# A change to a kernel

A Trainium2 kernel in raw Bass. Each change is traced through the code before it is run; then its result is given, and at the end why.

## The inputs

From the reference program:

~~~python
D_MODEL = 2048
BATCH = 1
SEQ = 256
DEPTH = 2
GRID_W = 64
CTX_LEN = 256
HD = 64
H_A = 8
D_A = H_A * HD
H_B = 12
HKV_B = 4
D_B = H_B * HD
KV_B = HKV_B * HD
H_C = 6
NOPE_C = 128
ROPE_DIM = 64
QK_C = NOPE_C + ROPE_DIM
V_C = 128
D_C = H_C * V_C
Q_LORA = 768
KV_LORA = 512
D_MIX = D_A + D_B + D_C
N_IN = 3 * D_A + D_B + 2 * KV_B + Q_LORA + KV_LORA + ROPE_DIM + D_MIX
NA_ROWS = 8
NA_COLS = 16
SW_WINDOW = 128
SW_BLOCK = 128
Q_BLOCK = 128
ROPE_BASE = 10000.0
ADA_SCALE = 0.5
EPS = 1e-6
NEG_INF = -1e30
DEPTH_2 = 1
N_META = 16
POOL_WIDTH = D_MODEL
POOL_WINDOWS = (2, 4, 8, 16)
N_POOL_GROUPS = len(POOL_WINDOWS)
POOL_GROUP = POOL_WIDTH // N_POOL_GROUPS
CONV_WIDTH = D_MODEL
CONV_K = 3
N_BRANCHES = 2
FFN_HIDDEN = ((8 * D_MODEL // 3 + 255) // 256) * 256
IN_PROJ_WIDTH = POOL_WIDTH + 3 * CONV_WIDTH + N_BRANCHES * D_MODEL
_drawn_inputs = setup_inputs
def setup_inputs(seed=0):
    out = dict(first_inputs(seed))
    for name, value in second_inputs(seed + 1).items():
        if name != "x":
            out[name + "_2"] = value
    return out
def setup_inputs(seed=0):
    import zlib
    import numpy as np
    out = dict(_drawn_inputs(seed))
    spreads = {}
    factors = {'norm_w': 8.0,
     'b_ada': 8.0,
     'qn_a': 8.0,
     'kn_a': 8.0,
     'rpb_a': 8.0,
     'qn_b': 8.0,
     'kn_b': 8.0,
     'sink_b': 8.0,
     'qa_norm': 8.0,
     'kva_norm': 8.0,
     'w_qb': 3.327,
     'qn_c': 8.0,
     'kn_c': 8.0,
     'norm_mix_g_2': 2.993,
     'b_gate_2': 8.0,
     'pool_scale_2': 47.021,
     'norm_ffn_g_2': 20.173,
     'norm_final_g_2': 7.772}
    for name, (base, spread) in spreads.items():
        noise = np.random.default_rng([zlib.crc32(name.encode()), seed]).standard_normal(out[name].shape)
        drawn = base * np.exp(spread * noise) if base else spread * noise
        out[name] = __import__('jax').numpy.asarray(drawn.astype(out[name].dtype))
    for name, factor in factors.items():
        out[name] = (out[name] * factor).astype(out[name].dtype)
    return out
~~~

## The kernel

This version passes the check below. Parts that the changes do not touch are left out, as marked.

~~~python
import concourse.bass as bass
import numpy as np
from concourse import mybir
F32 = mybir.dt.float32
F32R = mybir.dt.float32r
ALU = mybir.AluOpType
ACT = mybir.ActivationFunctionType
AXX = mybir.AxisListType.X
P = 128
D = 2048
DT = D // P
L = 256
DEPTH = 2
HD = 64
H_A, H_B, H_C = 8, 12, 6
NOPE, ROPE = 128, 64
QK_C = NOPE + ROPE
Q_LORA, KV_LORA = 768, 512
GRID_W, NA_COLS, NA_ROWS = 64, 16, 8
SW = 128
META = 16
N2 = META + L
FFN = 5632
FT = FFN // P
WINDOWS = (2, 4, 8, 16)
EPS = 1e-6
NEG = -1e30
BIG = 3e38
CH = 1024
RAW = 4
# ... lines 31 to 37 stand in the diff
UNITS = (("B", 0), ("B", 1), ("C", 0), ("B", 2), ("B", 3), ("C", 1), ("B", 4), ("B", 5), ("A", 0), ("C", 2), ("A", 1),
         ("A", 2), ("A", 3))
def rows_of(kind, tile):
    return {"A": [tile], "B": [4 + tile], "C": [10 + 2 * tile, 11 + 2 * tile]}[kind]
Y_ORDER = [y for unit in UNITS for y in rows_of(*unit)]
def table(fields):
    at, out = 0, {}
    for name, n in fields:
        out[name] = (at, at + n)
# ... lines 47 to 53 stand in the diff
    ("qa_norm", 2 * 6), ("kva_norm", 2 * 4), ("qn_n", 2), ("qn_r", 2), ("kn_n", 2), ("kn_r", 2),
    ("sink", 2 * H_B), ("cond", 2 * DT), ("norm_mix", DT), ("b_gate", 2 * DT),
    ("pool_scale", DT), ("conv_w", 3 * DT), ("norm_ffn", DT), ("norm_final", DT)])
class Sig:
    known = False
    def __init__(self, nc, name, step=1):
        self.sem, self.step, self.n, self.table = nc.alloc_semaphore(name), step, 0, {}
    def up(self, *keys):
        self.n += self.step
        for k in keys:
            self.table[k if isinstance(k, tuple) else (k,)] = self.n
        return self.sem, self.step
    def at(self, *key):
        return self.sem, self.table[key] if Sig.known else 0
    def last(self):
        return self.sem, self.n
class Quiet:
    def then_inc(self, sem, step):
        return self
    def wait_ge(self, sem, n):
        return self
# ... lines 75 to 78 left out
class Group:
    def __init__(self, kind, layer, index, kt, width, cols, n, x, pieces, source, ready=None):
        self.kind, self.layer, self.index, self.kt, self.width, self.cols = kind, layer, index, kt, width, cols
        self.n, self.x, self.pieces, self.source, self.ready = n, x, pieces, source, ready
        self.kpc = CH // width
        self.nch = -(-kt // self.kpc)
        self.base = self.before = self.after = self.id = None
X_KINDS = ("ckv", "cq0", "cq1", "kvb", "qb", "ka", "qa", "va", "wqb", "wkvb")
def cols_of(a, n, step=HD):
    return [(c, c + step) for c in range(a, a + n, step)]
def layer_groups(l):
    qa, ka, va = 0, 512, 1024
    qb, kb, vb = 1536, 2304, 2560
    cq, ckv, kpe, z = 2816, 3584, 4096, 4160
# ... lines 93 to 100 left out
    for kind, cols, tt in (("ckv", cols_of(ckv, 512), tk), ("cq0", cols_of(cq, 512), tq),
                           ("cq1", cols_of(cq + 512, 256) + hb[8:], tq),
                           ("kvb", cols_of(kb, 256) + cols_of(vb, 256), tk), ("qb", hb[:8], tq),
                           ("ka", cols_of(ka, 512), tk), ("qa", cols_of(qa, 512), tq),
                           ("va", cols_of(va, 512), tk)):
# ... lines 106 to 109 left out
    for i in range(3):
        second.append(Group("wkvb", l, i, 4, 512, cols_of(512 * i, 512), 512, "ckv", tk + 2, "w_kvb",
                            "ckv" if i == 0 else None))
    for i in range(4):
        third.append(Group("wout", l, i, DT, 512, [(512 * i, 512 * i + 512)], nq, "y", 4, "w_out",
                           "y" if i == 0 else None))
    return first, second, third
def tail_groups():
    def span(a):
# ... lines 119 to 131 stand in the diff
        mix.append(Group("gbr", None, j, DT, 512, span(5 * D + 512 * j), L, "latent", 1, "w_in_2"))
        mix.append(Group("mix", None, j, DT, 512, span(512 * j), L, "conv", 4, "conv_out_w_2",
                         "conv" if j == 0 else None))
    for j in range(4):
        mix.append(Group("wo", None, j, DT, 512, span(512 * j), L, "mixed", 4, "w_o_2", "mixed" if j == 0 else None))
    for g in range(FT // 2):
        ffn.append(Group("ffn", None, g, DT, 512, [(256 * g, 256 * g + 256), (FFN + 256 * g, FFN + 256 * g + 256)], L,
                         "hn", 2, "w_gate_up_2", "hn_ffn" if g == 0 else None))
# ... lines 140 to 144 left out
        self.kind, self.tile = UNITS[unit]
# ... lines 146 to 157 left out
class Plan:
# ... lines 159 to 161 left out
        self.queue, self.at, self.left = [], 0, {}
    def add(self, *step):
        self.steps.append(step)
# ... lines 165 to 180 left out
    def chunks(self, groups, made_before=0):
# ... lines 182 to 185 left out
        for g, after in zip(groups, groups[1:] + [None]):
# ... lines 187 to 190 left out
            for c in range(g.nch):
                if g.ready in ("h", "hn_mix", "hn_ffn", "cq", "y"):
                    upto = min(g.kt, 2 * c + 4)
# ... lines 194 to 197 left out
                    self.add("make_kv", g.layer, 3 * (g.index - 1) + c)
                while len(self.splits) < g.m0 + c + 1 + LEAD and self.at < len(self.queue):
                    self.split()
# ... lines 201 to 206 stand in the diff
                done = upto
                yield c
            self.pending = [(g, p) for p in range(g.pieces)]
# ... lines 210 to 219 left out
def make_plan():
    pl = Plan()
    every = []
    layers = [layer_groups(l) for l in range(DEPTH)]
    mix, ffn = tail_groups()
# ... lines 225 to 251 left out
    for l, (first, second, third) in enumerate(layers):
# ... lines 253 to 258 left out
        pl.left[l] = pl.owner
        pl.turn, pl.owner = 0, {0: None, 4: None}
# ... lines 261 to 274 left out
            pl.add("att", l, slots, s)
            next(chunks)
        pl.add("attended", l, slots)
# ... lines 278 to 292 stand in the diff
    pl = make_plan()
    S = {}
    def sig(name, step=1):
        S[name] = Sig(nc, name, step)
        return S[name]
    raw_in = [sig(f"raw_in{i}", 16) for i in range(RAW)]
    hi, lo, used, ada_used = sig("hi"), sig("lo"), sig("used"), sig("ada_used")
    a_ev, v_ev, p_ev, e_ev = sig("a_ev"), sig("v_ev"), sig("p_ev"), sig("e_ev")
    scored, turned, valued = sig("scored"), sig("turned"), sig("valued")
    maxed, normed, v_copied, a_copied, exped = (sig(n) for n in ("maxed", "normed", "v_copied", "a_copied", "exped"))
    y_made = sig("y_made")
    param_in, const_in, x_in, meta_in, rope_in = (
        sig(n, 16) for n in ("param_in", "const_in", "x_in", "meta_in", "rope_in"))
    xo_in = {a: sig(f"xo_in{a}", 16) for a in (0, 6, 12)}
# ... lines 307 to 313 stand in the diff
    def region(nbytes):
        at = place[0]
        place[0] += (nbytes + 31) // 32 * 32
        assert place[0] <= nc.sbuf_usable_end, (place[0], nc.sbuf_usable_end)
        return at
    def sb(name, shape, dt, at):
        return nc.alloc_sbuf_tensor_at("sb_" + name, list(shape), dt, offset=at)
# ... lines 321 to 334 left out
    raw = own("raw", [P, RAW, CH])
    whi = own("whi", [P, RING, CH], F32R)
# ... lines 337 to 342 left out
    HL = sb("lo", [P, DT, 512], F32R, block + HB)
# ... lines 344 to 347 left out
    T = sb("T", [P, 32, 512], F32, t_at)
# ... lines 349 to 351 left out
    VC = sb("vc", [P, 4, 768], F32, block + 6 * TB)
    KP = sb("kp", [P, 4, HD], F32, t_at + 32 * TB)
    s_at = t_at + 32 * TB + 1024
    SC = sb("scr", [P, 12, 512], F32, s_at)
# ... lines 356 to 360 left out
    NB = DT * N2 * 4
# ... lines 362 to 368 left out
    FL = sb("ffn_lo", [P, FT, N2], F32R, block + FT * N2 * 4)
    hn_at = block + 2 * FT * N2 * 4
    NH = sb("hn_hi", [P, DT, N2], F32R, hn_at)
    NL = sb("hn_lo", [P, DT, N2], F32R, hn_at + NB)
    t3_at = hn_at + 2 * NB
    res_at = block + 153600 - NB
    assert t3_at + 4 * N2 * 4 <= res_at and block + 5 * NB + 4 * (N2 + 2) * 4 <= hn_at
    RES = sb("res", [P, DT, N2], F32, res_at)
# ... lines 377 to 382 stand in the diff
        a, b = CONST[name]
        return const[0:rows, a:b]
    def Pm(name, i, n=1):
        a = PARAM[name][0] + i
        return param[:, a:a + n]
    ident = C("ident")
# ... lines 389 to 412 left out
    def parts(g, k):
        if g.x in ("h", "y"):
            return HH[:, k, 0:g.n], HL[:, k, 0:g.n]
        if g.x == "cq":
            return cq_parts(k)
# ... lines 418 to 425 stand in the diff
        return a[:, k, 0:g.n], b[:, k, 0:g.n]
    def p_of(t, h):
        if t.s % 3 < 2:
            return PB[:, t.s % 3, h, 0:t.nk]
        return whi_f[:, idle_split[t.layer] % RING, 512 * h:512 * h + t.nk]
    idle_split = [next(g.m0 + LEAD for g in pl.groups if g.kind == "wout" and g.layer == l) for l in range(DEPTH)]
# ... lines 432 to 442 left out
    drains = {"z": "a", "kpe": "a", "ckv": "av", "cq0": "av", "cq1": "av", "kvb": "av", "qb": "av", "ka": "av",
# ... lines 444 to 467 left out
    def sync_engine(SP):
        SP.dma_start(param[:, :], d["param"]).then_inc(*param_in.up("in"))
        for n, what in enumerate(pl.loads):
            s = n % RAW
            if n >= RAW:
                was = pl.loads[n - RAW]
                if was[0] == "ada":
                    SP.wait_ge(*ada_used.at(was[1], was[2]))
                else:
                    SP.wait_ge(*lo.at(was[0].id, was[1]))
            width = CH
            if what[0] != "ada":
# ... lines 480 to 488 stand in the diff
            if g == 0 and c == 0:
                PE.wait_ge(*a_ev.at("cond"))
            if c == 0 and g in ada_opens:
# ... lines 492 to 494 left out
            for j in range(2):
                k = 2 * c + j
                t = 32 * (k % 4)
                mm = PE.matmul(PS[t:t + 32, ada_bank(g), :], cond[:, k, :], raw[:, n % RAW, 512 * j:512 * j + 512],
                               start=k < 4, stop=k >= 12, tile_position=(0, t))
            mm.then_inc(*ada_used.up((g, c)))
        def ada_turn(g):
            PE.wait_ge(*a_ev.at("arow", g))
            for m in range(4):
                mm = PE.matmul(PS[:, ada_bank(g), 2 * m:2 * m + 2], arow_of(g)[:, m * P:(m + 1) * P], C("sum4"),
                               start=True, stop=True)
            mm.then_inc(*e_ev.up(("ada", g)))
        def mean(tag, buf, first, last, *keys):
            n, bank = squares_of(tag)[2:4]
            for t, a, w in token_tiles(n):
                mm = PE.matmul(PS[0:w, bank, t:t + 1], buf[:, a:a + w], C("mean"), start=first and t == 0, stop=last,
                               skip_group_check=True)
            mm.then_inc(*e_ev.up(*keys))
        def rstd_rows(tag):
            n, bank = squares_of(tag)[2:4]
            PE.wait_ge(*v_ev.at("recip", tag))
            for t, a, w in token_tiles(n):
                mm = PE.matmul(PS[:, bank, a:a + w], ssq[0:w, 0, t:t + 1].to_broadcast([w, P]), ident[0:w, 0:w],
                               start=True, stop=True)
            mm.then_inc(*e_ev.up(("rows", tag)))
        def ready(g, k):
# ... lines 521 to 534 left out
            elif g.ready == "ffn":
                PE.wait_ge(*v_ev.at("ffn", k))
        def banks_left(g):
            for e in drains[g.kind]:
                PE.wait_ge(*{"a": a_ev, "v": v_ev, "p": p_ev}[e].at("free", g.id))
# ... lines 540 to 542 left out
        def chunk(g, c):
            m = g.m0 + c
            s = m % RING
            PE.wait_ge(*lo.at(g.id, c))
# ... lines 547 to 551 left out
            for j, k in enumerate(ks):
# ... lines 553 to 556 left out
                xh, xl = parts(g, k)
                if g.kind in X_KINDS:
                    wh, wl = whi[:, s, w0:w0 + g.width], wlo[:, s, w0:w0 + g.width]
                    for t in range(g.n // P):
                        o = PS[:, g.base + t, 0:g.width]
                        xt = slice(P * t, P * t + P)
                        PE.matmul(o, xh[:, xt], wh, start=k == 0, stop=False)
                        PE.matmul(o, xh[:, xt], wl, start=False, stop=False)
                        mm = PE.matmul(o, xl[:, xt], wh, start=False, stop=k == g.kt - 1)
                else:
# ... lines 567 to 572 stand in the diff
            mm.then_inc(*used.up((g.id, c), *([("done", g.id)] if c == g.nch - 1 else [])))
        def evac(g, p):
            l = g.layer
            if g.kind == "kpe":
# ... lines 577 to 583 stand in the diff
                if t < 0:
                    return
                q = SC[:, 2 + t % 3, :]
                r = SC[:, 5 + t % 2, :]
                key = (g.id, t)
# ... lines 589 to 593 left out
                if g.kind in ("wqb", "wkvb"):
                    step = QK_C if g.kind == "wqb" else P
                    for h in range(2):
                        PE.transpose(PS[:, b, h * P:h * P + P], q[:, step * h:step * h + P], ident)
                    mm = PE.transpose(PS[:, b, 2 * P:3 * P], r[:, 0:P], ident)
                else:
                    for i in range(2 if g.kind == "kvb" else 4):
                        mm = PE.transpose(PS[:, b, i * P:i * P + P], q[:, i * P:i * P + P], ident)
                mm.then_inc(*e_ev.up(("pb", *key)))
            elif g.kind in ("wout", "wo", "down"):
# ... lines 604 to 606 left out
                if k == npool:
                    PE.wait_ge(*p_ev.at("sq", tag, npool - 1))
                    PE.wait_ge(*v_ev.at("free", before_last(g).id))
# ... lines 610 to 615 left out
        def attention_left(l, half):
            slots = slots_of(l)
            last = len(slots) - 1
            if half == 0:
                PE.wait_ge(*maxed.at(l, last, 1))
            else:
                PE.wait_ge(*v_copied.at(l, last))
                PE.wait_ge(*a_copied.at(l, last))
                PE.wait_ge(*y_made.at(l, slots[last].unit, slots[last].stream))
# ... lines 625 to 650 left out
        def values(l, slots, s):
# ... lines 652 to 658 left out
            if t.kind == "C":
                for h in range(2):
                    a = P * (2 * t.tile + h)
                    for i, kt in enumerate(kts):
                        mm = PE.matmul(PS[:, O_BANK, 256 * h:256 * h + 256], VC[:, kt, a:a + P], pt_of(t, h)[:, i, :],
                                       start=i == 0, stop=i == len(kts) - 1)
            else:
                v, a = (VA, P * t.tile) if t.kind == "A" else (VB, P * (t.tile // 3))
                for i, kt in enumerate(kts):
                    for h in range(2):
                        o = PS[64 * h:64 * h + 64, O_BANK, 256 * t.stream:256 * t.stream + 256]
                        mm = PE.matmul(o, v[:, kt, a + 64 * h:a + 64 * h + 64], pt_of(t, h)[:, i, :], start=i == 0,
                                       stop=i == len(kts) - 1)
            mm.then_inc(*valued.up((l, t.unit, t.stream)))
        def att(l, slots, s):
            if s >= 4 and slots[s - 4].ends_stream:
                values(l, slots, s - 4)
            if 2 <= s < len(slots) + 2:
                t = slots[s - 2]
                for h in range(2):
# ... lines 679 to 681 left out
                    for kt in range(t.nk // P):
                        mm = PE.transpose(PS[:, 4 + h, kt * P:kt * P + P], p_of(t, h)[:, kt * P:kt * P + P], ident)
# ... lines 684 to 716 left out
    O_BANK = 6
# ... lines 718 to 733 left out
    def scalar_engine(AC):
        def split(m):
            g, c, n = pl.splits[m]
            s, r = m % RING, n % RAW
            width = min(g.kpc, g.kt - c * g.kpc) * g.width
# ... lines 739 to 751 left out
        def square(tag, k):
            acc, bufs, n, _, npool = squares_of(tag)
            src = square_source(tag, k)
            if k == 0:
                AC.activation(acc[:, 0:n], src, ACT.Square).then_inc(*a_ev.up(("sq", tag, 0)))
# ... lines 757 to 762 left out
            AC.activation(bufs[k % 2][:, 0:n], src, ACT.Square).then_inc(*a_ev.up(("sq", tag, k)))
# ... lines 764 to 772 left out
        def make_h(l, k):
# ... lines 774 to 781 left out
            AC.wait_ge(*a_ev.last())
            if k == 0 and l:
                AC.wait_ge(*used.at("done", layer_last[l - 1].id))
            AC.activation(HH[:, k, :], SC[:, 3 + i, :], ACT.Copy).then_inc(*a_ev.up(("h", l, k)))
        def make_hn(tag, k):
            n = N2 if tag == "hn_mix" else L
            AC.wait_ge(*v_ev.at("xs", tag, k))
            AC.activation(NH[:, k, 0:n], T2[:, 4 + k % 2, 0:n], ACT.Copy).then_inc(*a_ev.up((tag, k)))
        def evac(g, p):
# ... lines 791 to 793 left out
            if g.kind == "z":
# ... lines 795 to 797 left out
                AC.activation(SC[:, 8 + p, 0:g.n], PS[:, g.base + p, 0:g.n], ACT.Silu).then_inc(
# ... lines 799 to 801 left out
            elif g.kind == "va":
                if p < 4:
                    AC.activation(VA[:, p, :], PS[:, g.base + p, :], ACT.Copy).then_inc(
# ... lines 805 to 814 left out
            elif g.kind == "u":
                k = 4 * g.index + p
                if k == 0:
# ... lines 818 to 824 stand in the diff
            elif g.kind == "gc":
# ... lines 826 to 832 stand in the diff
                AC.wait_ge(*v_ev.at("conv_y", k))
                AC.activation(CHI[:, k, 0:L], T3[:, p % 2, 0:L], ACT.Copy).then_inc(*a_ev.up(("conv", k)))
            elif g.kind == "ga":
# ... lines 836 to 838 left out
                AC.activation(T3[:, 2 + p % 2, 0:L], PS[:, g.base + p, 0:L], ACT.Sigmoid,
                              bias=Pm("b_gate", k)).then_inc(
# ... lines 841 to 848 left out
            elif g.kind == "mix":
                k = 4 * g.index + p
                AC.wait_ge(*v_ev.at("mix_y", k))
                AC.activation(PH[:, k, 0:L], T3[:, p % 2, 0:L], ACT.Copy).then_inc(*a_ev.up(("mixed", k)))
            elif g.kind == "ffn":
# ... lines 854 to 858 left out
                AC.activation(T3[:, 2 + p, 0:L], PS[:, g.base + p, 0:L], ACT.Silu).then_inc(
                    *a_ev.up(("silu", f), *([("free", gid)] if p == 1 else [])))
                AC.wait_ge(*v_ev.at("ffn_y", f))
                AC.activation(FH[:, f, 0:L], T3[:, p, 0:L], ACT.Copy).then_inc(*a_ev.up(("ffn", f)))
        def kpe(g, p):
            l = g.layer
            if p == 0:
                AC.activation(SC[:, 7, :], PS[:, g.base, :], ACT.Copy).then_inc(*a_ev.up(("kpt", l)))
                AC.wait_ge(*e_ev.at("kpt", l))
            t = p
            AC.activation(SC[:, 5, t * HD:(t + 1) * HD], PS[:, g.base, t * P:t * P + HD], ACT.Copy).then_inc(
# ... lines 870 to 874 left out
        def heads(g, p):
            l, nt = g.layer, g.n // P
            if p < nt:
# ... lines 878 to 880 left out
                src = PS[:, g.base + t, :]
# ... lines 882 to 884 left out
                if g.kind in ("ckv", "cq0"):
                    j = 2 if g.kind == "ckv" else 0
                    AC.activation(sq, src, ACT.Square, accum_out=rq[:, t, j:j + 1]).then_inc(*a_ev.up(("read", *key)))
                elif g.kind == "cq1":
                    AC.activation(sq[:, 0:256], src[:, 0:256], ACT.Square, accum_out=rq[:, t, 1:2])
                    AC.activation(sq[:, 256:512], src[:, 256:512], ACT.Square).then_inc(
                        *a_ev.up(("sqh", *key), ("read", *key)))
                elif g.kind == "kvb":
                    AC.activation(sq[:, 0:256], src[:, 0:256], ACT.Square).then_inc(*a_ev.up(("sqh", *key)))
                    AC.activation(VB[:, t, :], src[:, 256:512], ACT.Copy).then_inc(*a_ev.up(("read", *key)))
# ... lines 895 to 914 left out
            if t >= 0:
# ... lines 916 to 936 left out
                elif g.kind in ("qb", "kvb"):
                    tile, w_ = norm_tiles(l)[g.kind]
                    ins = out(tile, 2 if g.kind == "kvb" else 4, 0, None if lat else w_)
                elif g.kind in ("qa", "ka"):
                    tile, w_ = norm_tiles(l)[g.kind]
# ... lines 942 to 1053 left out
    def vector_engine(VE):
        def mine(ins, *keys):
            return ins.then_inc(*v_ev.up(*keys))
        def split(m):
            g, c, n = pl.splits[m]
# ... lines 1059 to 1064 stand in the diff
            VE.wait_ge(*e_ev.at("ada", g))
            if g == 0:
                VE.wait_ge(*param_in.at("in"))
            a0 = PARAM["b_ada"][0] + 4 * g
# ... lines 1069 to 1072 left out
        def rstd(tag, dst):
# ... lines 1074 to 1081 left out
            VE.tensor_copy(dst[:, 0:n], PS[:, bank, 0:n]).then_inc(*v_ev.up(("rstd", tag)))
            VE.wait_ge(*v_ev.last())
        def layer_scale(l):
            nw = param[:, PARAM["norm_w"][0] + DT * l:PARAM["norm_w"][0] + DT * (l + 1)]
            VE.wait_ge(*v_ev.at("ada", 7 if l == 0 else 19))
            for t in range(2):
                VE.scalar_tensor_tensor(amul[:, :, t], ada[:, 48 * l + DT:48 * l + 2 * DT, t], 1.0, nw, ALU.add,
                                        ALU.mult).then_inc(*v_ev.up(("amul", l)))
            rstd("x" if l == 0 else 0, SC[:, 0, :])
        def scaled(l, k):
            if k >= 2:
                VE.wait_ge(*a_ev.at("hb", l, k - 2))
            for t in range(2):
                c = slice(256 * t, 256 * t + 256)
                ins = VE.scalar_tensor_tensor(SC[:, 1 + k % 2, c], T[:, k, c], amul[:, k, t:t + 1], SC[:, 0, c],
                                              ALU.mult, ALU.mult)
            ins.then_inc(*v_ev.up(("xs", l, k)))
        def make_h(l, k):
            if k == 0:
                scaled(l, 0)
            if k + 1 < DT:
                scaled(l, k + 1)
# ... lines 1104 to 1109 stand in the diff
                VE.wait_ge(*v_ev.at(tag, k - 2))
            VE.scalar_tensor_tensor(T2[:, 4 + k % 2, 0:n], RES[:, k, N2 - n:], Pm(wname, k), T2[:, 1, 0:n], ALU.mult,
                                    ALU.mult).then_inc(*v_ev.up(("xs", tag, k)))
        def make_hn(tag, k):
            n = N2 if tag == "hn_mix" else L
# ... lines 1115 to 1119 left out
            VE.tensor_tensor(NL[:, k, 0:n], T2[:, 4 + k % 2, 0:n], NH[:, k, 0:n].bitcast(F32),
                             ALU.subtract).then_inc(*v_ev.up((tag, k)))
        def evac(g, p):
# ... lines 1123 to 1127 left out
            elif g.kind == "wout":
# ... lines 1129 to 1131 left out
                for t in range(1 if l else 2):
                    c = slice(256 * t, 256 * t + 256)
                    o = RES[:, k, META:] if l else T[:, k, c]
                    ins = VE.scalar_tensor_tensor(o, PS[:, g.base + p, c], ada[:, 48 * l + 2 * DT + k, t:t + 1],
                                                  T[:, 16 + k, c], ALU.mult, ALU.add)
                ins.then_inc(*v_ev.up(("x", l, k), *([("free", gid)] if p == 3 else [])))
            elif g.kind in ("wo", "down"):
# ... lines 1139 to 1144 stand in the diff
                if k == 0:
                    VE.wait_ge(*v_ev.at("hn_mix", DT - 1))
                    for j in range(8):
                        ins = VE.memset(T2[:, j, 0:16], 0.0)
                    ins.then_inc(*v_ev.up(("zeroed",)))
                VE.wait_ge(*a_ev.at("u", k))
# ... lines 1151 to 1158 stand in the diff
                                        T2[:, base, 16 + META:16 + N2], ALU.mult, ALU.subtract).then_inc(
                    *v_ev.up(("pool_sum", k)))
                VE.wait_ge(*a_ev.at("pooled", k))
                VE.tensor_tensor(PL[:, k, 0:L], T2[:, base + 3, 0:L], PH[:, k, 0:L].bitcast(F32), ALU.subtract).then_inc(
                    *v_ev.up(("pooled", k)))
            elif g.kind == "ya":
                for m in range(4):
                    k = 4 * g.index + m
                    ins = VE.tensor_scalar(YA[:, k, 0:L], PS[:, g.base + m, 0:L], Pm("pool_scale", k), None, ALU.mult)
                ins.then_inc(*v_ev.up(("ya", g.index), ("free", gid)))
# ... lines 1169 to 1175 stand in the diff
                Y = T3[:, p % 2, 0:L]
                VE.wait_ge(*v_ev.at("cv", g.index))
                if k >= 2:
                    VE.wait_ge(*v_ev.at("conv", k - 2))
                VE.tensor_scalar(Y, CV[:, p, META - 2:N2 - 2], Pm("conv_w", k), None, ALU.mult).then_inc(*v_ev.up())
                for tap in (1, 2):
                    VE.wait_ge(*v_ev.last())
                    VE.scalar_tensor_tensor(Y, CV[:, p, META - 2 + tap:N2 - 2 + tap], Pm("conv_w", DT * tap + k), Y,
                                            ALU.mult, ALU.add).then_inc(*v_ev.up())
                VE.wait_ge(*v_ev.last())
                VE.tensor_tensor(Y, Y, PS[:, g.base + p, 0:L], ALU.mult).then_inc(
                    *v_ev.up(("conv_y", k), *([("free", gid), ("conv_read", g.index)] if p == 3 else [])))
                VE.wait_ge(*a_ev.at("conv", k))
                VE.tensor_tensor(CLO[:, k, 0:L], Y, CHI[:, k, 0:L].bitcast(F32), ALU.subtract).then_inc(
                    *v_ev.up(("conv", k)))
            elif g.kind == "ga":
                k = 4 * g.index + p
                VE.wait_ge(*a_ev.at("ga", k))
                VE.tensor_tensor(YA[:, k, 0:L], YA[:, k, 0:L], T3[:, 2 + p % 2, 0:L], ALU.mult).then_inc(
                    *v_ev.up(("gated", k)))
            elif g.kind == "mix":
# ... lines 1197 to 1202 left out
                VE.tensor_tensor(Y, PS[:, g.base + p, 0:L], G4[:, p, 0:L], ALU.mult).then_inc(
                    *v_ev.up(*([("free", gid), ("mix_read", g.index)] if p == 3 else [])))
                VE.wait_ge(*v_ev.last())
                VE.tensor_tensor(Y, Y, YA[:, k, 0:L], ALU.add).then_inc(*v_ev.up(("mix_y", k)))
                VE.wait_ge(*a_ev.at("mixed", k))
                VE.tensor_tensor(PL[:, k, 0:L], Y, PH[:, k, 0:L].bitcast(F32), ALU.subtract).then_inc(
                    *v_ev.up(("mixed", k)))
            elif g.kind == "ffn":
# ... lines 1211 to 1213 left out
                if f >= 2:
                    VE.wait_ge(*v_ev.at("ffn", f - 2))
                VE.tensor_tensor(Y, T3[:, 2 + p, 0:L], PS[:, g.base + 2 + p, 0:L], ALU.mult).then_inc(
                    *v_ev.up(("ffn_y", f), *([("free", gid)] if p == 1 else [])))
                VE.wait_ge(*a_ev.at("ffn", f))
                VE.tensor_tensor(FL[:, f, 0:L], Y, FH[:, f, 0:L].bitcast(F32), ALU.subtract).then_inc(*v_ev.up(("ffn", f)))
        def heads(g, p):
            l, nt = g.layer, g.n // P
            if p < nt:
# ... lines 1223 to 1225 left out
                src = PS[:, g.base + t, :]
                j = 1 + (g.id * 4 + t) % 6
                lat = t < 2
                if t >= 3:
                    VE.wait_ge(*e_ev.at("pb", g.id, t - 3))
                if t >= 2 and g.kind == "wqb":
                    VE.wait_ge(*e_ev.at("pb", g.id, t - 2))
                if g.kind in ("ckv", "cq0"):
                    VE.wait_ge(*a_ev.at("read", *key))
                    VE.tensor_copy(q, src).then_inc(*v_ev.up(("made", *key)))
                elif g.kind in heads_at:
# ... lines 1237 to 1249 left out
                    if g.kind in rope_kind and lat:
                        VE.wait_ge(*p_ev.at("swapped", *key))
                        w_ = rope[:, rope_kind[g.kind], 0, t * HD:(t + 1) * HD].unsqueeze(1).to_broadcast([P, n, HD])
# ... lines 1253 to 1256 left out
                else:
                    VE.wait_ge(*a_ev.at("sqh", *key))
                    if g.kind == "wqb":
# ... lines 1260 to 1275 left out
                        if lat:
# ... lines 1277 to 1279 left out
                            w_ = rope[:, 2, 0, t * HD:(t + 1) * HD].unsqueeze(1).to_broadcast([P, 2, HD])
# ... lines 1281 to 1307 left out
            if t >= 0:
                key = (g.id, t)
                free = [("free", g.id)] if t == nt - 1 else []
                if g.kind in ("wqb", "wkvb"):
                    VE.wait_ge(*a_ev.at("pa", *key))
                    tile = (query_rope if g.kind == "wqb" else key_rope)(g.index)
                    w_ = wq[:, 4 * l + 3:4 * l + 4] if g.kind == "wqb" else Pm("kn_r", l)
# ... lines 1315 to 1358 left out
        def att(l, slots, s):
            if 1 <= s <= len(slots):
# ... lines 1361 to 1368 left out
                for h in range(2):
                    p_ = p_of(t, h)
                    VE.tensor_scalar(p_, p_, st_[:, 2, h:h + 1], None, ALU.mult).then_inc(*normed.up((l, s - 1, h)))
# ... lines 1372 to 1380 left out
            if t is not None:
# ... lines 1382 to 1384 left out
                for h, y in enumerate(ys):
# ... lines 1386 to 1388 left out
                    src = PS[:, O_BANK, 256 * h:256 * h + 256] if t.kind == "C" else PS[:, O_BANK, n]
                    ins = VE.tensor_tensor(y_rows(y)[:, n], src, ZB[:, i % 2, n], ALU.mult)
                ins.then_inc(*y_made.up((l, t.unit, t.stream)))
        for st in pl.steps:
            if st[0] == "start":
# ... lines 1394 to 1399 left out
                VE.tensor_scalar(nsink[:, :], param[:, s0:s0 + 2 * H_B], -1.0, None, ALU.mult).then_inc(*v_ev.up(("wq",)))
                VE.wait_ge(*v_ev.last())
# ... lines 1402 to 1429 left out
                att(*st[1:])
            elif st[0] == "rq":
                VE.tensor_tensor(rq[:, :, 0], rq[:, :, 0], rq[:, :, 1], ALU.add).then_inc(*v_ev.up(("rq_sum", st[1])))
# ... lines 1433 to 1443 stand in the diff
            layer_last[g.layer] = g
    def pool_engine(PO):
        def square(tag, k):
            acc, bufs, n, _, npool = squares_of(tag)
            if 1 <= k < npool:
                PO.wait_ge(*a_ev.at("sq", tag, k))
                if k > 1:
                    PO.wait_ge(*p_ev.last())
# ... lines 1452 to 1454 left out
        def make_rope(l):
            PO.wait_ge(*rope_in.at(l))
            for j, name in enumerate(("cos", "sin")):
                v = rope[:, :, j, :]
                PO.tensor_tensor(v, v, C(name).unsqueeze(1).to_broadcast([P, 4, 2 * HD]), ALU.mult).then_inc(*p_ev.up())
            PO.wait_ge(*p_ev.last())
            for kind, scale in ((0, HD ** -0.5), (2, QK_C ** -0.5)):
                v = rope[:, kind, :, :]
                PO.tensor_scalar(v, v, float(scale), None, ALU.mult).then_inc(*p_ev.up(("rope", l)))
            PO.wait_ge(*p_ev.last())
        def swap(dst, src, n, kind, t, *keys):
            w_ = rope[:, kind, 1, t * HD:(t + 1) * HD].rearrange("p (b c) -> p b c", c=32)
            PO.wait_ge(*p_ev.last())
# ... lines 1468 to 1473 left out
        def heads(g, p):
# ... lines 1475 to 1489 left out
            elif g.kind == "wkvb":
                j = 1 + (g.id * 4 + t) % 6
                PO.wait_ge(*v_ev.at("rs", *key))
                if t >= 2:
                    PO.wait_ge(*e_ev.at("pb", g.id, t - 2))
                PO.tensor_tensor(r[:, 0:P].rearrange("p (h c) -> p h c", c=HD),
                                 KP[:, t, :].unsqueeze(1).to_broadcast([P, 2, HD]),
                                 ssq[:, j, 0:2].unsqueeze(2).to_broadcast([P, 2, HD]), ALU.mult).then_inc(
                    *p_ev.up(("roped", *key)))
        def kpe(g, t):
            l = g.layer
            PO.wait_ge(*a_ev.at("kp", l, t))
            src = SC[:, 5, t * HD:(t + 1) * HD]
            if t >= 2:
                PO.tensor_copy(KP[:, t, :], src).then_inc(*p_ev.up(("kp", l, t), *([("free", g.id)] if t == 3 else [])))
# ... lines 1505 to 1515 left out
        def load_x(l, a, b):
            n, src = (L, d["x1"]) if l else (2 * L, d["x"])
# ... lines 1518 to 1524 left out
            PO.tensor_tensor(v, v, C("cols").unsqueeze(1).to_broadcast([P, 4 * H_A, GRID_W]), ALU.add).then_inc(
                *p_ev.up(("bias", l, t)))
        for st in pl.steps:
# ... lines 1528 to 1536 left out
            elif st[0] == "evac":
                g, p = st[1:]
                if g.kind == "z":
                    i = 4 * g.index + p
                    PO.wait_ge(*a_ev.at("z", g.layer, i))
                    PO.dma_start(d["z"][i][:, 0:g.n], SC[:, 8 + p, 0:g.n]).then_inc(*z_out[p].up((g.layer, g.index)))
# ... lines 1543 to 1564 left out
            elif st[0] == "attended":
                l, slots = st[1:]
                last = slots[-1]
                PO.wait_ge(*valued.at(l, last.unit, last.stream))
# ... lines 1569 to 1575 left out
                else:
                    PO.wait_ge(*y_made.at(l, last.unit, last.stream))
                    PO.dma_start(RES[:, :, 0:META], d["meta"]).then_inc(*meta_in.up("in"))
            elif st[0] == "layer" and st[1] == 1:
                PO.wait_ge(*v_ev.at("x", 0, DT - 1))
                PO.dma_start(d["x1"], T[:, 0:16, :]).then_inc(*x_out.up("out"))
                PO.wait_ge(*x_out.at("out"))
# ... lines 1583 to 1595 left out
def constants():
    c = np.zeros((P, NCONST), np.float32)
    def put(name, v):
        a, b = CONST[name]
# ... lines 1600 to 1605 stand in the diff
    b[:, 0:P] = band[P:, :P]
    b[:, 2 * P:3 * P] = band[:P, P:]
    put("band", b)
    qc = i % GRID_W
    start = np.clip(qc - NA_COLS // 2, 0, GRID_W - NA_COLS)[:, None]
    kc = np.arange(GRID_W)[None, :]
    put("cols", np.where((kc >= start) & (kc < start + NA_COLS), 0.0, NEG).astype(np.float32))
# ... lines 1613 to 1622 left out
    sum4 = np.zeros((P, 2), np.float32)
# ... lines 1624 to 1628 left out
def pack(inputs):
# ... lines 1630 to 1635 left out
    for n, what in enumerate(loads):
        if what[0] == "ada":
            g, c = what[1:]
            w = f["w_ada"][g // 12]
            k0, nk, cols, width = 2 * c, 2, [(g % 12 * 512, g % 12 * 512 + 512)], 512
        else:
# ... lines 1642 to 1647 left out
            k0, nk, cols, width = c * g.kpc, min(g.kpc, g.kt - c * g.kpc), g.cols, g.width
        blk = w[k0 * P:(k0 + nk) * P].reshape(nk, P, -1)
        dst = stream[n, :, :nk * width].reshape(P, nk, width)
        at = 0
# ... lines 1652 to 1655 left out
    def put(name, v):
        a, b = PARAM[name]
        par[:, a:b] = v
    def cols(v):
# ... lines 1660 to 1662 left out
    for n in ("qn_a", "kn_a", "qn_b", "kn_b"):
        put(n, np.tile(f[n].T, (2, 1)))
    put("qa_norm", cols(f["qa_norm"]))
    put("kva_norm", cols(f["kva_norm"]))
    for n in ("qn", "kn"):
        put(n + "_n", f[n + "_c"][:, :NOPE].T)
        put(n + "_r", np.tile(f[n + "_c"][:, NOPE:].T, (2, 1)))
# ... lines 1670 to 1699 left out
def program(nc, arrays):
    d = {n: nc.dram_tensor(f"in_{n}", v.shape, F32, kind="ExternalInput").ap() for n, v in arrays.items()}
    d["z"] = nc.dram_tensor("z_scratch", (DT, P, 512), F32, kind="Internal").ap()
    d["x1"] = nc.dram_tensor("x_scratch", (P, DT, 512), F32, kind="Internal").ap()
# ... lines 1704 to 1714 left out
~~~

## The check

Each version is built for the chip and then run in the instruction-level simulator with its race detector on. The run must end, and the outputs must be finite and agree with the reference within bounds. A version can fail by a data race, a semaphore race, a deadlock, NaN or inf, wrong values, a read of memory that it has not written, or a refusal by the build. The simulator fills memory that was never written with NaN and refuses most reads of bytes that still belong to an earlier tile.

## Change 1, to the kernel above

~~~diff
--- before.py
+++ after.py
@@ -31,7 +31,7 @@
 RING = 3
 LEAD = 2
 ADA_FIRST = 8
-ADA_PACE = ([8, 0] + [3, 3, 2, 0] * 11, [8, 0] + [2, 2, 2, 2, 0, 0] * 3)
+ADA_PACE = ([8, 0] + [4, 2, 2, 0] * 11, [8, 0] + [2, 2, 2, 2, 0, 0] * 3)
 B_ORDER = [h for g in (0, 6) for a in range(g, g + 3) for h in (a, a + 3)]
 T_QB, T_KB, T_VB, T_QA, T_KA, T_VA, T_CQ, T_CKV = 0, 6, 8, 10, 14, 18, 22, 28
 T_QN = 22
@@ -47,7 +47,7 @@
         at += n
     return out, at
 CONST, NCONST = table([
-    ("ident", P), ("band", 5 * P), ("cols", GRID_W), ("cos", 2 * HD), ("sin", 2 * HD), ("mean", 1), ("sum4", 2),
+    ("ident", P), ("fold", HD), ("band", 5 * P), ("cols", GRID_W), ("cos", 2 * HD), ("sin", 2 * HD), ("mean", 1), ("sum4", 2),
     ("eps", 1)])
 PARAM, NPARAM = table([
     ("b_ada", 2 * 48), ("norm_w", 2 * DT), ("qn_a", 2), ("kn_a", 2), ("qn_b", 2), ("kn_b", 2),
@@ -119,13 +119,13 @@
         return [(a, a + 512)]
     mix, ffn = [], []
     for g in range(4):
-        mix.append(Group("u", None, g, DT, 512, span(512 * g), N2, "hn", 4, "w_in_2", "hn_mix" if g == 0 else None))
+        mix.append(Group("u", None, g, DT, 512, span(512 * g), L + WINDOWS[g], "hn", 4, "w_in_2", "hn_mix" if g == 0 else None))
     for j in range(4):
-        mix.append(Group("gc", None, j, DT, 512, span(2 * D + 512 * j), N2, "hn", 1, "w_in_2"))
+        mix.append(Group("gc", None, j, DT, 512, span(2 * D + 512 * j), L + 2, "hn", 1, "w_in_2"))
         if j == 0:
             for g in range(4):
                 mix.append(Group("ya", None, g, 4, 512, [(0, 512)], L, "pooled", 1, "pool_w_2", "pooled"))
-        mix.append(Group("v", None, j, DT, 512, span(3 * D + 512 * j), N2, "hn", 1, "w_in_2"))
+        mix.append(Group("v", None, j, DT, 512, span(3 * D + 512 * j), L + 2, "hn", 1, "w_in_2"))
         mix.append(Group("gb", None, j, DT, 512, span(D + 512 * j), L, "latent", 4, "w_in_2"))
     for j in range(4):
         mix.append(Group("ga", None, j, DT, 512, span(4 * D + 512 * j), L, "latent", 4, "w_in_2"))
@@ -201,6 +201,8 @@
                 if c == g.nch - 1 and after is not None and done == len(waiting):
                     g.after = after
                 self.add("chunk", g, c)
+                if g.kind in ("wout", "wo", "down") and g.index == 2 and c == 0:
+                    self.add("sqrt_table")
                 upto = -(-(c + 1) * len(waiting) // g.nch)
                 for p in waiting[done:upto]:
                     self.add("evac", *p)
@@ -278,15 +280,12 @@
         for _ in chunks:
             pass
         pl.flush()
-        pl.add("sqrt_table")
     pl.add("tail")
     pl.gemm(mix)
     pl.flush()
-    pl.add("sqrt_table")
     pl.add("ffn")
     pl.gemm(ffn)
     pl.flush()
-    pl.add("sqrt_table")
     pl.add("final")
     return pl
 def build(nc, d):
@@ -307,7 +306,8 @@
     bias_in = [sig(f"bias_in{t}", 16) for t in range(2)]
     z_out = [sig(f"z_out{m}", 16) for m in range(4)]
     z_in = [sig(f"z_in{m}", 16) for m in range(2)]
-    x_out, out_out = sig("x_out", 16), sig("out_out", 16)
+    x_out = sig("x_out", 16)
+    out_out = [sig(f"out_out{j}", 16) for j in range(4)]
     by_engine = {"PE": (used, ada_used, e_ev, scored, turned, valued), "AC": (hi, a_ev, a_copied, exped),
                  "VE": (lo, v_ev, maxed, normed, v_copied, y_made), "PO": (p_ev,)}
     place = [(nc.sbuf_base + 63) // 64 * 64]
@@ -377,6 +377,7 @@
     T2 = sb("tmp2", [P, 8, N2 + 16], F32, block + 3 * NB)
     T3 = sb("tmp3", [P, 4, N2], F32, t3_at)
     T4 = sb("tmp4", [P, 4, N2], F32, hn_at)
+    SCALED = sb("scaled", [P, DT, L], F32, hn_at + 4 * N2 * 4)
     CV = sb("cv", [P, 4, N2 + 2], F32, block + 5 * NB)
     PS = nc.alloc_psum_tensor("ps", [P, 8, 512], F32)
     def C(name, rows=P):
@@ -418,8 +419,7 @@
         if g.x == "ckv":
             return ckv_parts(k)
         if g.x in ("hn", "latent"):
-            a = META if g.x == "latent" else 0
-            return NH[:, k, a:a + g.n], NL[:, k, a:a + g.n]
+            return NH[:, k, N2 - g.n:N2], NL[:, k, N2 - g.n:N2]
         if g.x == "pooled":
             return PH[:, 4 * g.index + k, 0:g.n], PL[:, 4 * g.index + k, 0:g.n]
         a, b = {"conv": (CHI, CLO), "mixed": (PH, PL), "ffn": (FH, FL)}[g.x]
@@ -480,9 +480,11 @@
                 g, c = what
                 width = min(g.kpc, g.kt - c * g.kpc) * g.width
             SP.dma_start(raw[:, s, 0:width], d["stream"][n][:, 0:width]).then_inc(*raw_in[s].up(n))
-        SP.wait_ge(*v_ev.at("final"))
-        SP.dma_start(d["out"], RES[:, :, META:]).then_inc(*out_out.up("out"))
-        SP.wait_ge(*out_out.at("out"))
+        for j in range(4):
+            SP.wait_ge(*v_ev.at("final", j))
+            SP.dma_start(d["out"][:, 4 * j:4 * j + 4, :], SCALED[:, 4 * j:4 * j + 4, :]).then_inc(*out_out[j].up("out"))
+        for j in range(4):
+            SP.wait_ge(*out_out[j].at("out"))
     def tensor_engine(PE):
         def ada_chunk(g, c, n):
             PE.wait_ge(*raw_in[n % RAW].at(n))
@@ -567,6 +569,10 @@
                     for t in range(g.width // P):
                         o = PS[:, g.base + t, 0:g.n]
                         w = slice(w0 + t * P, w0 + t * P + P)
+                        if g.kind == "kpe":
+                            PE.matmul(o, whi[:, s, w], xh, start=k == 0, stop=False)
+                            mm = PE.matmul(o, whi[:, s, w], xl, start=False, stop=k == g.kt - 1)
+                            continue
                         PE.matmul(o, whi[:, s, w], xh, start=k == 0, stop=False)
                         PE.matmul(o, whi[:, s, w], xl, start=False, stop=False)
                         mm = PE.matmul(o, wlo[:, s, w], xh, start=False, stop=k == g.kt - 1)
@@ -577,7 +583,8 @@
                 if p == 0:
                     PE.wait_ge(*a_ev.at("kpt", l))
                     for t in range(4):
-                        mm = PE.transpose(PS[:, g.base, t * P:(t + 1) * P], SC[:, 7, t * P:(t + 1) * P], ident)
+                        mm = PE.matmul(PS[:, g.base, t * P:t * P + HD], SC[:, 7, t * P:(t + 1) * P], C("fold"), start=True,
+                                       stop=True)
                     mm.then_inc(*e_ev.up(("kpt", l)))
             elif g.kind in X_KINDS and g.kind != "va":
                 t = p - 2
@@ -818,7 +825,7 @@
                     AC.wait_ge(*v_ev.at("zeroed"))
                 if k >= 2:
                     AC.wait_ge(*v_ev.at("pooled", k - 2))
-                AC.activation(T2[:, 4 * (p % 2), 16:16 + N2], PS[:, g.base + p, 0:N2], ACT.Copy).then_inc(
+                AC.activation(T2[:, 4 * (p % 2), 16 + N2 - g.n:16 + N2], PS[:, g.base + p, 0:g.n], ACT.Copy).then_inc(
                     *a_ev.up(("u", k), *([("free", gid)] if p == 3 else [])))
                 AC.wait_ge(*v_ev.at("pool_sum", k))
                 AC.activation(PH[:, k, 0:L], T2[:, 4 * (p % 2) + 3, 0:L], ACT.Copy).then_inc(*a_ev.up(("pooled", k)))
@@ -826,7 +833,7 @@
                 if g.index:
                     AC.wait_ge(*v_ev.at("conv_read", g.index - 1))
                 for m in range(4):
-                    ins = AC.activation(CV[:, m, 0:N2], PS[:, g.base + m, 0:N2], ACT.Copy)
+                    ins = AC.activation(CV[:, m, META - 2:N2], PS[:, g.base + m, 0:g.n], ACT.Copy)
                 ins.then_inc(*a_ev.up(("gc", g.index), ("free", gid)))
             elif g.kind == "gb":
                 k = 4 * g.index + p
@@ -1059,6 +1066,11 @@
             s, r = m % RING, n % RAW
             width = min(g.kpc, g.kt - c * g.kpc) * g.width
             VE.wait_ge(*hi.at(g.id, c))
+            if g.kind == "kpe":
+                v = whi[:, s, 0:width].rearrange("p (a b) -> p a b", b=P)[:, :, HD:P]
+                w_ = raw[:, r, 0:width].rearrange("p (a b) -> p a b", b=P)[:, :, HD:P]
+                VE.tensor_tensor(v, w_, v.bitcast(F32), ALU.subtract).then_inc(*lo.up((g.id, c)))
+                return
             VE.tensor_tensor(wlo[:, s, 0:width], raw[:, r, 0:width], whi[:, s, 0:width].bitcast(F32),
                              ALU.subtract).then_inc(*lo.up((g.id, c)))
         def ada_add(g):
@@ -1104,6 +1116,8 @@
             VE.wait_ge(*a_ev.at("h", l, k))
             VE.tensor_tensor(HL[:, k, :], SC[:, 3 + k % 2, :], HH[:, k, :].bitcast(F32), ALU.subtract).then_inc(
                 *v_ev.up(("h", l, k)))
+        def scaled_out(k):
+            VE.tensor_scalar(SCALED[:, k, :], RES[:, k, META:], Pm("norm_final", k), None, ALU.mult).then_inc(*v_ev.up())
         def scaled_hn(tag, k):
             n, wname = (N2, "norm_mix") if tag == "hn_mix" else (L, "norm_ffn")
             if k >= 2:
@@ -1139,6 +1153,9 @@
                 k = 4 * g.index + p
                 VE.tensor_tensor(RES[:, k, META:], RES[:, k, META:], PS[:, g.base + p, 0:L], ALU.add).then_inc(
                     *v_ev.up(("x", g.kind, k), *([("free", gid)] if p == 3 else [])))
+                if g.kind == "down" and k < DT - 4:
+                    VE.wait_ge(*v_ev.last())
+                    scaled_out(k)
             elif g.kind == "u":
                 k, w_ = 4 * g.index + p, WINDOWS[g.index]
                 base = 4 * (p % 2)
@@ -1151,8 +1168,9 @@
                 src, step = base, 1
                 while step < w_:
                     dst = base + 1 + (src - base) % 2
-                    VE.tensor_tensor(T2[:, dst, 16:16 + N2], T2[:, src, 16:16 + N2], T2[:, src, 16 - step:16 + N2 - step],
-                                     ALU.add).then_inc(*v_ev.up())
+                    a, b = 16 + N2 - g.n + 2 * step - 1, 16 + N2
+                    VE.tensor_tensor(T2[:, dst, a:b], T2[:, src, a:b], T2[:, src, a - step:b - step], ALU.add).then_inc(
+                        *v_ev.up())
                     VE.wait_ge(*v_ev.last())
                     src, step = dst, step * 2
                 VE.scalar_tensor_tensor(T2[:, base + 3, 0:L], T2[:, src, 16 + META:16 + N2], 1.0 / w_,
@@ -1169,7 +1187,8 @@
             elif g.kind == "v":
                 VE.wait_ge(*a_ev.at("gc", g.index))
                 for m in range(4):
-                    ins = VE.tensor_tensor(CV[:, m, 0:N2], CV[:, m, 0:N2], PS[:, g.base + m, 0:N2], ALU.mult)
+                    o = CV[:, m, META - 2:N2]
+                    ins = VE.tensor_tensor(o, o, PS[:, g.base + m, 0:g.n], ALU.mult)
                 ins.then_inc(*v_ev.up(("cv", g.index), ("free", gid)))
             elif g.kind == "gb":
                 k = 4 * g.index + p
@@ -1433,11 +1452,13 @@
             elif st[0] == "barrier":
                 barrier(VE, "VE", st[1])
             elif st[0] == "final":
+                for k in range(DT - 4, DT):
+                    scaled_out(k)
                 rstd("down", T4[:, 1, :])
-                for k in range(DT):
-                    ins = VE.scalar_tensor_tensor(RES[:, k, META:], RES[:, k, META:], Pm("norm_final", k),
-                                                  T4[:, 1, 0:L], ALU.mult, ALU.mult)
-                ins.then_inc(*v_ev.up(("final",)))
+                for j in range(4):
+                    o = SCALED[:, 4 * j:4 * j + 4, :]
+                    VE.tensor_tensor(o, o, T4[:, 1, 0:L].unsqueeze(1).to_broadcast([P, 4, L]), ALU.mult).then_inc(
+                        *v_ev.up(("final", j)))
     layer_last = [None] * DEPTH
     for g in pl.groups:
         if g.kind == "wout" and g.index == 3:
@@ -1600,6 +1621,7 @@
         c[:v.shape[0], a:b] = v
     i = np.arange(P)
     put("ident", np.eye(P, dtype=np.float32))
+    put("fold", np.tile(np.eye(HD, dtype=np.float32), (2, 1)))
     q = np.arange(L)
     band = np.where(np.abs(q[:, None] - q[None, :]) <= SW, 0.0, NEG).astype(np.float32)
     b = np.zeros((P, 5 * P), np.float32)
~~~

### Trace

1. The diff hunk by hunk.
 - `ADA_PACE`: pace list, `[3,3,2,0]` becomes `[4,2,2,0]`.
 - `CONST`: new `fold`, 64 columns, 256 bytes per partition.
 - Groups `u`: n = L + WINDOWS[g]. Groups `gc` and `v`: n = L + 2.
 - `chunks` now adds `sqrt_table` in the third group of `wout`, `wo`, `down`; three later ones are removed.
 - `out_out` becomes four semaphores.
 - `SCALED` at `hn_at + 4*N2*4`.
 - `parts`: operand slice for `hn` and `latent`.
 - SP output in four DMAs.
 - `kpe`: two matmuls and a fold matmul; the low half is written in place in `whi`.
 - `u`, `gc`, `v` evacuations use shorter columns.
 - `scaled_out` and the new `final`.

2. Does the pace list lose an ada chunk? 3+3+2+0 = 8 and 4+2+2+0 = 8, repeated 11 times, after the same 8 and 0. The total is equal. Some chunks move earlier within a period; loads, PE and VE all follow the same plan, which `make_plan` builds.

3. Is the kpe arithmetic sound? AC fills `whi`, and `VE.wait_ge(*hi.at(g.id, c))` precedes the write to columns 64 to 127 of each 128-column block. Each becomes raw minus rounded raw. PE waits `lo.at(g.id, c)`, so both halves are in place.
 If both halves hold the same kpe columns, PSUM partitions 0 to 63 hold hi times x and 64 to 127 hold lo times x. The columns of the kpe group are in lines left out, so this duplication cannot be confirmed.
 `fold` is [128, 64], with ones at rows j and 64+j. With lhsT `SC[:, 7, tP:(t+1)P]` of 128 by 128, the output is [128 tokens, 64], the sum of both halves. AC reads exactly `t*P:t*P + HD`. All operands are fp32 in SBUF and the output is fp32 in PSUM. Each `start=True` clears bits of the bank but not data, so four disjoint 64-column results stand, as the Trainium skill's page on PSUM states.

4. Do the pooling windows stay inside written columns? AC writes T2 from a0 = 16 + 272 - n.
 - g = 0: n = 258, a0 = 30. Step 1 writes from 31, reading from 30. The final read begins at 32.
 - g = 2: n = 264, a0 = 24. Steps 1, 2, 4 write from 25, 27, 31, reading back to 24, 25, 27.
 - g = 3: n = 272, a0 = 16. Step 8 writes from 31, reading from 23, which step 4 wrote.
 All closed, and every window is complete.

5. Does the convolution read an unwritten column of `CV`? `gc` writes 14:272, 258 columns, and `v` multiplies the same span. Taps read 14:270, 15:271 and 16:272. The operand is `NH[:, k, 14:272]`, so columns and tokens agree.

6. Does the `parts` slice serve every group? The new line is `NH[:, k, N2 - g.n:N2]`.
 - `u`, g = 0: 14:272, right, because hn_mix fills 0:272.
 - latent groups: 16:272, equal to the old META offset.
 - `ffn`: the group is `Group("ffn", None, g, DT, 512, [...], L, "hn", 2, ...)`, so x is "hn" and n is 256. The slice is 16:272. The old line gave a = 0, so 0:256.
 Where does hn_ffn lie? `n = N2 if tag == "hn_mix" else L`, and AC writes `NH[:, k, 0:n]`, so 0:256. VE writes `NL[:, k, 0:n]` likewise. Its source is `T2[:, 4 + k % 2, 0:n]`, filled from `RES[:, k, N2 - n:]`, so column 0 is latent token 0. Neither writer moved in the diff.
 Thus FFN column 0 takes token 16, column 128 takes token 144, and column 239 takes token 255. Columns 240 to 255 read NH 256:272, which still hold hn_mix of latent tokens 240 to 255, finite and written. No earlier branch of `parts` catches "hn".

7. Does anything shift the result back? FH and FL are written at 0:L from PSUM 0:L, `down` reads `a[:, k, 0:g.n]`, and its evacuation adds PSUM 0:L to `RES[:, k, META:]`. Token i therefore receives the FFN output of token i + 16. `norm_ffn_g_2` is scaled by 20.173, so this term should not be negligible beside the residual. The values are finite and wrong.

8. Does `SCALED` overlap live bytes? It spans hn_at + 4352 to + 20736, inside NH and NL (each 17408 bytes), above T4 and below T3 at hn_at + 34816. It is first written in the `down` evacuation, whose matmuls follow all ffn matmuls in PE order, which start and complete in program order. The lines holding the wait for the group are left out. The reads of NH precede it.

9. Is `scaled_out` ordered after its RES write? For k < 12 a `VE.wait_ge(*v_ev.last())` stands between. In `final`, `scaled_out(12)` to `scaled_out(15)` follow the last evacuations with no printed wait; each has three VE instructions between write and read. The Trainium skill's VectorE page says the drain alone does not make a same-engine read safe, but that one intervening op removed the stale read measured. Whether the detector flags this is not settled by the printed lines, and lines 1123 to 1127 are left out. It stays a possible race.

10. The final multiply and output. `rstd` ends with `VE.wait_ge(*v_ev.last())`, so all `SCALED` rows are complete. Each of the four multiplies carries its own key, and SP waits `v_ev.at("final", j)` before sending rows 4j to 4j+3. Each DMA has its own semaphore, and all four are awaited. The 0-step broadcast of T4 is a legal input.

11. Moving `sqrt_table`: its AC code is left out. A table moved earlier affects which activation table is resident; no semaphore is seen to hang on it.

12. Weighing. The ffn operand shift of step 6 is certain on every schedule and yields finite numbers from the wrong tokens. The unwaited RES reads of step 9 are a possible race that would be reported sooner if flagged. The forecast is a run that ends with outputs outside the bounds.

Verdict before the run: it gives wrong values (chance of passing: 3 in 100).

### Result

The version failed with a data race.

~~~text
RaceCondition: Single-core race (core 0)
READ(sb_res_93) without proper synchronization with prior op WRITE(sb_res_93) which is DVE instruction #2669, but this READ is only synchronized with DVE instructions through #2668.
Prior Instruction I-35324 : DVE TensorTensor wait:S[used]>=818 out=[dt.float32@sb_res_93_set+3280:[[4352, 128], [1, 256]]] in=[dt.float32@sb_res_93_set+3280:[[4352, 128], [1, 256]], dt.float32@ps_set+2048:[[4096, 128], [1, 256]]] op=AluOpType.add  update:S[v_ev]++1
Current Instruction I-35328 : DVE TensorScalarPtr out=[dt.float32@sb_scaled_97_set+3072:[[4096, 128], [1, 256]]] in=[dt.float32@sb_res_93_set+3280:[[4352, 128], [1, 256]], dt.float32@sb_param_50_set+360:[[364, 128], [1, 1]]] op0=AluOpType.mult reverse0=False op1=AluOpType.bypass reverse1=False apply_transpose=False is_tensor_scalar_addr=False is_scalar_tensor_tensor=False is_tensor_tensor_scan=False negate_second_output=False  update:S[v_ev]++1
~~~

## Trying a fix

Step 9: DVE #2669 writes `RES` row 12 (3280 = 12*272 + 16); I-35328, `scaled_out(12)`, reads it, synchronized only through #2668. `final` needs the wait that rows 0 to 11 have. Step 6's `parts` slice, a separate fault, is mended for "ffn" too.

~~~diff
--- before.py
+++ after.py
@@ -420,5 +420,6 @@
             return ckv_parts(k)
         if g.x in ("hn", "latent"):
-            return NH[:, k, N2 - g.n:N2], NL[:, k, N2 - g.n:N2]
+            b = L if g.kind == "ffn" else N2
+            return NH[:, k, b - g.n:b], NL[:, k, b - g.n:b]
         if g.x == "pooled":
             return PH[:, 4 * g.index + k, 0:g.n], PL[:, 4 * g.index + k, 0:g.n]
@@ -1453,4 +1454,5 @@
                 barrier(VE, "VE", st[1])
             elif st[0] == "final":
+                VE.wait_ge(*v_ev.last())
                 for k in range(DT - 4, DT):
                     scaled_out(k)
~~~

`v_ev.last()` counts the residual adds of rows 12 to 15, so one wait covers all four `scaled_out` reads and cannot deadlock, since those adds precede it. The ffn operand becomes 0:256 again, while u, gc, v and latent keep their slices. No space or semaphore is added. What remains is the duplicated kpe columns in left-out lines and the moved `sqrt_table`, both likely sound; a later race in the output is the smaller risk. Chance of passing: 88 in 100.

The patched version passed the check.

The pass confirms both hunks together; neither was run alone, and the patched version was not run on a chip. The wait cures the unordered reads and the `parts` line restores the tokens of `hn_ffn`, with the rest of the change kept. The wait also orders `scaled_out(12)` after the adds of rows 13 to 15, which the read of row 12 alone does not need. No printed line shows another place to mend.

## Why change 1 failed

The rule comes from the message: a Vector read of bytes that an earlier Vector instruction wrote needs a wait that covers the write, or an explicit drain between the two. In the earlier kernel `rstd` came first, and its closing `VE.wait_ge(*v_ev.last())` covered these RES reads; the change put `scaled_out` in front of it.

The second fault has its own rule: an operand's slice has to name the columns where its writer put the tokens that the group needs. `make_hn` writes the 256 latent tokens of `hn_ffn` to columns 0:256, whereas for `hn_mix` they lie in 16:272.

On a chip, the Trainium skill's VectorE page says one intervening Vector op removed the stale reads measured. Here three vector instructions appear to stand between each write and its read, so harm is unlikely. This exact sequence was not run on a chip.

The trace in hindsight. Step 9 found the exact reads, "with no printed wait", then left them as "a possible race", citing intervening ops that helped on silicon, lines left out, and doubt whether the detector would flag them. That measurement speaks for the chip, not for the race detector that the check switches on. The printed code pointed the other way: the same diff waits before `scaled_out(k)` for k < 12, and `rstd` and the convolution wait on `v_ev.last()` between dependent Vector ops. The missing wait does not depend on schedule.

Step 12 then ranked the ffn shift first, although the detector stops the run before outputs are compared.

Steps 6 and 7 hold by the code: the ffn operand took columns 16:272 while hn_ffn sits in 0:256. The failing run did not reach that comparison, so the size of the error was not measured. The patched version removes the shift with `b = L if g.kind == "ffn" else N2`. The recounted offsets in steps 4 and 8 stand.

To carry over. When reads are moved ahead of a helper that ends in a wait, look for another wait covering their writes, even on one Vector queue; intervening ops do not satisfy this race detector, and its report precedes any value comparison.
